# A change to a kernel

A Trainium2 kernel in Tile. Each change is traced through the code before it is run; then its result is given, and at the end why.

## The inputs

From the reference program:

~~~python
D_MODEL = 2048
BATCH = 1
SEQ = 128
DEPTH = 1
DEC_BATCH = 1
DEC_SEQ = 512
PAST_LEN = 128
GRID_W = 64
H_A = 16
HEAD_A = 64
W_A = H_A * HEAD_A
H_B = 16
W_B = 1024
BLK_B = W_B // H_B
CONV_W = 4
CONV_PAD_L = 2
CONV_PAD_R = CONV_W - 1 - CONV_PAD_L
LORA_DEC = 96
LORA_ICLR = 96
LORA_VRES = 64
LRU_C = 8.0
RMS_EPS = 1e-6
GN_EPS = 64e-5
N_IN = 4 * W_A + 2 * W_B + 2 * D_MODEL
SPLITS = (W_A, 2 * W_A, 3 * W_A, 4 * W_A, 4 * W_A + W_B, 4 * W_A + 2 * W_B, 4 * W_A + 2 * W_B + D_MODEL)
kernel_name = 'bidir_rwkv7_rglru_prefix_diffusion_step'
_drawn_inputs = setup_inputs
def setup_inputs(seed: int = 0) -> dict:
    key = jax.random.key(seed)
    ks = iter(jax.random.split(key, 48))
    L, D = DEPTH, D_MODEL
    def nrm(shape, s):
        return jax.random.normal(next(ks), shape, jnp.float32) * s
    def uni(shape, lo, hi):
        return jax.random.uniform(next(ks), shape, jnp.float32, lo, hi)
    inp = {}
    inp['x_prompt'] = nrm((BATCH, SEQ, D), 1.0)
    inp['x_sample'] = nrm((DEC_BATCH, DEC_SEQ, D), 1.0)
    inp['c'] = nrm((DEC_BATCH, D), 1.0)
    inp['state_rwkv'] = nrm((DEC_BATCH, L, 2, H_A, HEAD_A, HEAD_A), 0.5)
    inp['state_lru'] = nrm((DEC_BATCH, L, 2, W_B), 0.5)
    inp['c_ctx'] = nrm((D,), 1.0)
    inp['norm_g'] = 1.0 + nrm((L, D), 0.1)
    inp['ada_w'] = nrm((L, D, 3 * D), 0.5 * D ** -0.5)
    inp['ada_b'] = nrm((L, 3 * D), 0.02)
    inp['w_in'] = nrm((L, D, N_IN), D ** -0.5)
    inp['mu_rkv'] = uni((L, 3, W_A), 0.0, 1.0)
    inp['dec_w0'] = uni((L, 2, W_A), -3.0, 1.0)
    inp['dec_w1'] = nrm((L, 2, D, LORA_DEC), D ** -0.5)
    inp['dec_w2'] = nrm((L, 2, LORA_DEC, W_A), 0.5 * LORA_DEC ** -0.5)
    inp['iclr_w0'] = nrm((L, 2, W_A), 0.5)
    inp['iclr_w1'] = nrm((L, 2, D, LORA_ICLR), D ** -0.5)
    inp['iclr_w2'] = nrm((L, 2, LORA_ICLR, W_A), 0.5 * LORA_ICLR ** -0.5)
    inp['vres_w0'] = nrm((L - 1, W_A), 0.5)
    inp['vres_w1'] = nrm((L - 1, D, LORA_VRES), D ** -0.5)
    inp['vres_w2'] = nrm((L - 1, LORA_VRES, W_A), 0.5 * LORA_VRES ** -0.5)
    inp['k_k'] = 0.85 + nrm((L, W_A), 0.05)
    inp['k_a'] = 1.0 + nrm((L, W_A), 0.05)
    inp['r_k'] = nrm((L, H_A, HEAD_A), 0.1)
    inp['lnx_g'] = 1.0 + nrm((L, W_A), 0.1)
    inp['lnx_b'] = nrm((L, W_A), 0.02)
    inp['w_out_a'] = nrm((L, W_A, D), W_A ** -0.5)
    inp['conv_w'] = nrm((L, CONV_W, W_B), CONV_W ** -0.5)
    inp['conv_b'] = nrm((L, W_B), 0.02)
    inp['gr_w'] = nrm((L, 2, H_B, BLK_B, BLK_B), BLK_B ** -0.5)
    inp['gr_b'] = nrm((L, 2, W_B), 0.02)
    inp['gi_w'] = nrm((L, 2, H_B, BLK_B, BLK_B), BLK_B ** -0.5)
    inp['gi_b'] = nrm((L, 2, W_B), 0.02)
    a_root = uni((L, 2, W_B), 0.9, 0.999) ** (1.0 / LRU_C)
    inp['lru_lambda'] = jnp.log(a_root) - jnp.log1p(-a_root)
    inp['w_out_b'] = nrm((L, W_B, D), W_B ** -0.5)
    inp['w_out'] = nrm((L, D, D), D ** -0.5)
    inp['final_g'] = 1.0 + nrm((D,), 0.1)
    return inp
def setup_inputs(seed=0):
    import zlib
    import numpy as np
    out = dict(_drawn_inputs(seed))
    spreads = {}
    factors = {'state_rwkv': 6.058,
     'lnx_g': 5.235,
     'lnx_b': 29.386,
     'gr_b': 8.0,
     'gi_b': 7.472,
     'state_lru': 2.947}
    for name, (base, spread) in spreads.items():
        noise = np.random.default_rng([zlib.crc32(name.encode()), seed]).standard_normal(out[name].shape)
        drawn = base * np.exp(spread * noise) if base else spread * noise
        out[name] = __import__('jax').numpy.asarray(drawn.astype(out[name].dtype))
    for name, factor in factors.items():
        out[name] = (out[name] * factor).astype(out[name].dtype)
    return out
~~~

## The kernel

This version passes the check below. Parts that the changes do not touch are left out, as marked.

~~~python
from contextlib import ExitStack
import math
import numpy as np
import concourse.bass as bass
import concourse.tile as tile
from concourse import mybir
from concourse._compat import with_exitstack
F32 = mybir.dt.float32
F32R = mybir.dt.float32r
AF = mybir.ActivationFunctionType
ALU = mybir.AluOpType
PSUM = bass.MemoryType.PSUM
DRAM = bass.MemoryType.DRAM
P = 128
D = 2048
KT = D // P
WA = 1024
NT = WA // P
TS = 512
TP = 128
T = TS + TP
HT = T // 2
CH = 64
NC = T // CH
LR = 96
SLOT = 660
RMS_EPS = 1e-6
GN_EPS = 64e-5
DECAY = math.exp(-0.5)
PAR = ["mu0", "mu1", "mu2", "k_k", "k_a", "r_k", "lnx_g", "lnx_b", "cw0", "cw1", "cw2", "cw3", "conv_b",
       "dw0", "dw1", "iw0", "iw1", "grb0", "grb1", "gib0", "gib1", "lam0", "lam1", "h00", "h01"]
NPAR = len(PAR)
C_ID, C_ONE, C_BLK, C_MSK, C_SEL, C_SCAN = 0, 128, 256, 384, 640, 642
C_END = C_SCAN + T
HB = CH // 2
NB = 4 * NC
def _consts():
    c = np.zeros((P, C_END), np.float32)
    p = np.arange(P)
    j = (p % CH)[:, None]
    t = np.arange(CH)[None, :]
    c[:, C_ID:C_ID + P] = np.eye(P)
    c[:, C_ONE:C_ONE + P] = 1.0
    c[:, C_BLK:C_BLK + P] = (p[:, None] // CH == p[None, :] // CH)
    c[:, C_MSK:C_MSK + 256] = np.concatenate([j < t, j <= t, j > t, j >= t], 1)
    c[:, C_SEL:C_SEL + 2] = p[:, None] % 32 == np.arange(2)[None, :]
    c[:, C_SCAN:C_SCAN + T] = np.arange(T)[None, :] % CH != 0
    return c
# ... lines 49 to 53 left out
    def wtiles(w, m):
        k, n = w.shape
        return w.reshape(k // (8 * P), 8, P, n // m, m).transpose(3, 0, 2, 1, 4).reshape(n // m, k // (8 * P), P, 8 * m)
# ... lines 57 to 83 left out
OUTS = {"y_out": (KT, P, T), "s_out": (NT, P, 2, CH), "h_out": (P, 2, NT)}
@with_exitstack
def step_kernel(ctx: ExitStack, tc: tile.TileContext, xt, w_in, w_a, w_b, w_o, lw1, lw2, ada_w, ada_b, cond, gains,
                par, gw, s0, cst, y_out, s_out, h_out):
    nc = tc.nc
    V, S, G, PE = nc.vector, nc.scalar, nc.gpsimd, nc.tensor
    ctx.enter_context(tc.manual_schedule())
    keep = ctx.enter_context(tc.tile_pool(name="keep", bufs=1))
    wpool = ctx.enter_context(tc.tile_pool(name="wpool", bufs=3))
    dram = ctx.enter_context(tc.tile_pool(name="dram", bufs=1, space=DRAM))
    pp = ctx.enter_context(tc.tile_pool(name="pp", bufs=2, space=PSUM))
    pr = ctx.enter_context(tc.tile_pool(name="pr", bufs=4, space=PSUM))
    def ps2():
        return pp.tile([P, 2, 512], F32, tag="pj", name="pj")
    def ps1():
        return pr.tile([P, 512], F32, tag="rw", name="rw")
    c = keep.tile([P, C_END], F32, name="c")
    nc.sync.dma_start(c, cst)
    ident, ones, blk = c[:, C_ID:C_ID + P], c[:, C_ONE:C_ONE + P], c[:, C_BLK:C_BLK + P]
    sel = c[:, C_SEL:C_SEL + 2]
    smask = c[:, C_SCAN:C_SCAN + T]
    pt = keep.tile([P, NPAR, NT], F32, name="pt")
    gn = keep.tile([P, 2, KT], F32, name="gn")
    adb = keep.tile([P, 3, KT], F32, name="adb")
    mod = keep.tile([P, 3, KT, 2], F32, name="mod")
    hfin = keep.tile([P, 2, NT], F32, name="hfin")
    epsr = keep.tile([P, 2], F32, name="epsr")
    dv = keep.tile([P, 19, NT], F32, name="dv")
    sp4 = keep.tile([P, 2, NT], F32, name="sp4")
    sp4n = keep.tile([P, 2, NT], F32, name="sp4n")
    def pc(name, i):
        k = PAR.index(name)
        return pt[:, k, i:i + 1]
    def dc(k, i):
        return dv[:, k, i:i + 1]
    def derive(pool):
# ... lines 120 to 127 left out
        t0, t1, t2 = (pool.tile([P, 2, NT], F32, name=f"t{k}") for k in range(3))
# ... lines 129 to 138 left out
        V.tensor_tensor(t2, t2, t0, ALU.mult)
        V.tensor_scalar(t1, lam, -4.0, 0.0, ALU.mult, ALU.max)
        V.tensor_scalar(t2, t2, 8.0, None, ALU.mult)
        V.tensor_tensor(sp4, t1, t2, ALU.add)
        V.tensor_scalar(sp4n, sp4, -1.0, None, ALU.mult)
    side, waiting = [], []
    pace = [0.0, 1.0]
    def later(n, fn):
        waiting.append([n, fn])
    def advance():
        for w in waiting:
            w[0] -= 1
        for w in [w for w in waiting if w[0] <= 0]:
            waiting.remove(w)
            w[1]()
    def tick():
        advance()
        pace[0] += pace[1]
        while pace[0] >= 1.0:
            pace[0] -= 1.0
            while side:
                try:
                    next(side[0])
                    break
                except StopIteration:
                    side.pop(0)
    def drain():
        while side:
            try:
                next(side[0])
            except StopIteration:
                side.pop(0)
            advance()
        while waiting:
            advance()
    stream = []
    def add(ap, nk):
        r = []
        for h in range(nk // 8):
            for q in range(2):
                stream.append((ap[h], q))
                r.append(len(stream) - 1)
        return r
# ... lines 182 to 187 left out
    M_AFTER = 2
    hosts, nm = [], 0
    for i in range(NT):
        n = 3 if i < NT - 1 else 2 * KT - nm - M_AFTER
        seq = [("m", nm + k) for k in range(n)]
        nm += n
        if i < NT - 1:
            seq += [("r", i + 1), ("k", i + 1), ("v", i + 1)]
        seq += [("ga", i)]
        hosts.append(seq)
    off = {"r": 0, "k": NT, "v": 2 * NT, "ga": 3 * NT, "m": 6 * NT}
    order = [(q, 0) for q in "rkv"] + [h for s in hosts for h in s] + [("m", 2 * KT - M_AFTER + k) for k in range(M_AFTER)]
    for n, i in order:
        jobs[n, i] = add(w_in[off[n] + i], 16)
# ... lines 202 to 208 left out
    def fetch(j):
        while pos[0] < min(j, len(stream)):
            ap, q = stream[pos[0]]
            if q == 0:
                r = wpool.tile([P, 8 * P], F32, tag="wr", name="wr")
                nc.sync.dma_start(r, ap)
                raws[pos[0]] = raws[pos[0] + 1] = r
            pos[0] += 1
    def split(j):
        while pos[1] < min(j, len(stream)):
            k = pos[1]
            r = raws.pop(k)[:, 4 * P * stream[k][1]:4 * P * (stream[k][1] + 1)]
            h = wpool.tile([P, 4 * P], F32R, tag="wh", name="wh")
            lo = wpool.tile([P, 4 * P], F32R, tag="wl", name="wl")
            S.activation(h, r, AF.Copy)
            V.tensor_tensor(lo, r, h.bitcast(F32), ALU.subtract)
            parts[k] = (h, lo)
            pos[1] += 1
    def piece(j, xs, hs, k0, nk, ticks=True):
        fetch(j + 6)
        split(j + 3)
        h, lo = parts.pop(j)
        for q in range(4):
            k = k0 + q
            xh, xl = xs[k]
            wh, wl = h[:, q * P:(q + 1) * P], lo[:, q * P:(q + 1) * P]
            for a, (w, x) in enumerate(((wh, xh), (wh, xl), (wl, xh))):
                for s in range(2):
                    PE.matmul(hs[s][:, :HT], w, x[:, s * HT:(s + 1) * HT],
                              start=(k == 0 and a == 0), stop=(k == nk - 1 and a == 2))
            if ticks and q % 2:
                tick()
    def product(key, xs):
        js = jobs[key]
        ps = ps2()
        for n, j in enumerate(js):
            piece(j, xs, [ps[:, 0], ps[:, 1]], 4 * n, 4 * len(js))
        return ps
    def halves(t):
        return t[:, :T].rearrange("p (a b) -> p a b", a=2)
    def chunks(t, n=CH):
        return t[:, :T].rearrange("p (c n) -> p c n", n=n)
    xs = []
    for k in range(KT):
        xs.append((keep.tile([P, T], F32R, name=f"xh{k}"), keep.tile([P, T], F32R, name=f"xl{k}")))
    mstack = ExitStack()
    sc = mstack.enter_context(tc.tile_pool(name="cpool", bufs=1)).tile([P, KT, 32], F32, name="sc")
    def modulation(third, n, pool, bufs, ps):
        pm = ps()
        for g in range(4):
            wt = pool.tile([P, 4, 512], F32, tag="adaw", name="adaw", bufs=bufs)
            nc.sync.dma_start(wt, ada_w[third, n, g].rearrange("p (q c) -> p q c", q=4))
            yield
            for q in range(4):
                PE.matmul(pm[32 * q:32 * q + 32, :], sc[:, 4 * g + q], wt[:, q], start=(g == 0), stop=(g == 3),
                          skip_group_check=True, tile_position=(0, 32 * q))
        ms = pool.tile([P, 512], F32, tag="ms", name="ms", bufs=2)
        S.activation(ms, pm, AF.Copy)
        yield
        pq = ps()
        for b in range(4):
            PE.matmul(pq[:, 2 * b:2 * b + 2], ms[:, P * b:P * (b + 1)], sel, start=True, stop=True)
        bias = adb[:, third, 4 * n:4 * n + 4].unsqueeze(2).to_broadcast([P, 4, 2])
        V.tensor_tensor(mod[:, third, 4 * n:4 * n + 4], pq[:, 0:8].rearrange("p (b s) -> p b s", s=2), bias, ALU.add)
    hid_raw = []
    with tc.tile_pool(name="start", bufs=1) as st:
        ct = st.tile([P, KT, 2], F32, name="ct")
        nc.sync.dma_start(ct, cond)
        xr = st.tile([P, KT, T], F32, name="xr")
# ... lines 278 to 286 left out
        for k in range(KT):
            sq = st.tile([P, T], F32, tag="sq", name="sq", bufs=2)
# ... lines 289 to 291 left out
        rstd = st.tile([P, T], F32, name="rstd")
# ... lines 293 to 297 left out
        derive(st)
        acc = [ps2(), ps2(), None]
        acc = [[a[:, 0], a[:, 1]] for a in acc[:2]]
        acc.append([ps1(), ps1()])
        for n in range(4):
            fetch(6 * (n // 2) + 6)
            for third in range(2):
                for _ in modulation(third, n, st, 3, ps1):
                    pass
            kn = slice(4 * n, 4 * n + 4)
            V.tensor_scalar(mod[:, 1, kn], mod[:, 1, kn], 1.0, None, ALU.add)
            V.tensor_tensor(mod[:, 1, kn], mod[:, 1, kn], gn[:, 0, kn].unsqueeze(2).to_broadcast([P, 4, 2]), ALU.mult)
# ... lines 310 to 317 left out
    thl = [[dram.tile([P, T], F32, name=f"thl{i}_{w}") for w in range(4)] for i in range(NT)]
    yad = [dram.tile([P, T], F32, name=f"yad{i}") for i in range(NT)]
    ybd = [dram.tile([P, T], F32, name=f"ybd{i}") for i in range(NT)]
    thm = [dram.tile([P, T], F32, name=f"thm{i}") for i in range(2 * KT)]
    early = {}
    with tc.tile_pool(name="lru", bufs=1) as lp:
        def slot(name):
            return lp.tile([P, SLOT], F32, tag="ls", name=name, bufs=20)
        w2 = lp.tile([LR, 4, WA], F32, name="w2")
# ... lines 327 to 343 left out
        def lora(i):
            for w in range(4):
                th = slot("th")
                for s in range(2):
                    p_ = ps1()
                    PE.matmul(p_[:, :HT], w2[:, w, i * P:(i + 1) * P], hid[w][:LR, s * HT:(s + 1) * HT],
                              start=True, stop=True)
                    S.activation(th[:, s * HT:(s + 1) * HT], p_[:, :HT], AF.Tanh, scale=0.5, bias=dc(9 + w, i))
                later(2, lambda w=w, th=th: nc.sync.dma_start(thl[i][w], th[:, :T]))
                yield
        def lru(i, xb, sg):
            o1 = TS + 3
            gwt = lp.tile([P, 4, P], F32, tag="gwt", name="gwt", bufs=2)
# ... lines 357 to 411 left out
        def gates():
            for n in range(4):
                yield from modulation(2, n, lp, 2, ps1)
                yield
        pace[1] = 1.2
        for i in range(NT):
            side.append(lora(i))
            xb = slot("xb")
            o1 = TS + 3
            G.memset(xb[:, 0:2], 0.0)
# ... lines 422 to 430 left out
            V.scalar_tensor_tensor(halves(sg), halves(sg), 1.0, ps[:, :, :HT], ALU.add, ALU.mult)
            side.append(lru(i, xb, sg))
            if i == 1:
                side.append(gates())
        pace[1] = 2.0
        early["r"] = product(("r", 0), xs)
        drain()
        nc.sync.dma_start(h_out, hfin)
    mstack.close()
    mpool = ctx.enter_context(tc.tile_pool(name="mpool", bufs=1))
    scr = [[[dram.tile([4, NC, HB, HB], F32, name=f"scr{i}_{d}_{w}") for w in range(3)] for d in range(2)]
           for i in range(2)]
    with tc.tile_pool(name="rwkv", bufs=1) as rp:
        def slot(name):
            return rp.tile([P, SLOT], F32, tag="rs", name=name, bufs=11)
        def mixed(q, i):
            ps = early.pop("rkv"[q], None) if i == 0 else None
            if ps is None:
                ps = product(("rkv"[q], i), xs)
            z = slot("z")
            zr = z[:, :528].rearrange("p (r n) -> p r n", n=66)
            zp = z[:, 528:658]
            G.memset(zr[:, :, 0:1], 0.0)
            G.memset(zr[:, :, 65:66], 0.0)
            G.memset(zp[:, 0:1], 0.0)
            G.memset(zp[:, 129:130], 0.0)
            S.activation(zr[:, 0:5, 1:65], ps[:, 0, :HT].rearrange("p (r n) -> p r n", n=64), AF.Copy)
            S.activation(zr[:, 5:8, 1:65], ps[:, 1, :192].rearrange("p (r n) -> p r n", n=64), AF.Copy)
            S.activation(zp[:, 1:129], ps[:, 1, 192:HT], AF.Copy)
            o = slot("rkv"[q])
            S.activation(halves(o), ps[:, :, :HT], AF.Copy, scale=dc(q, i))
            s = slot("sh")
            sv = chunks(s)
            V.tensor_tensor(sv[:, 0:8], zr[:, :, 0:64], zr[:, :, 2:66], ALU.add)
            V.tensor_tensor(sv[:, 1:8], sv[:, 1:8], zr[:, 0:7, 1:65], ALU.add)
            V.tensor_tensor(sv[:, 0:7], sv[:, 0:7], zr[:, 1:8, 1:65], ALU.add)
            V.tensor_tensor(s[:, TS:T], zp[:, 0:128], zp[:, 2:130], ALU.add)
            V.scalar_tensor_tensor(o[:, :TS], s[:, :TS], dc(3 + q, i), o[:, :TS], ALU.mult, ALU.add)
            V.scalar_tensor_tensor(o[:, TS:T], s[:, TS:T], dc(6 + q, i), o[:, TS:T], ALU.mult, ALU.add)
            return o
        gate_a = {}
        mask = [c[:, C_MSK + P * d:C_MSK + P * (d + 1)].rearrange("p (a t) -> p a t", a=2) for d in range(2)]
        qm = [rp.tile([P, NC, CH], F32, name=f"qm{d}") for d in range(2)]
        xn, xi = (rp.tile([P, HB, HB], F32, name=n) for n in ("xn", "xi"))
        for t in (*qm, xn, xi):
            G.memset(t, 0.0)
        NV = 64 + NB
        def hd(e):
            return slice(CH * e, CH * e + CH)
        def rwkv(i, r, k, v):
            th = []
            def load(d):
                for w in (d, 2 + d):
                    t = slot("th")
                    nc.sync.dma_start(t[:, :T], thl[i][w])
                    th.append(t)
            load(0)
            nk = slot("nk")
            V.tensor_scalar(nk[:, :T], k[:, :T], dc(18, i), None, ALU.mult)
            q = slot("q")
            S.activation(q[:, :T], nk[:, :T], AF.Square)
            yield
            yield
            pq = [ps1(), ps1()]
            for s in range(2):
                PE.matmul(pq[s][:, :HT], blk, q[:, s * HT:(s + 1) * HT], start=True, stop=True)
            for s in range(2):
                S.activation(q[:, s * HT:(s + 1) * HT], pq[s][:, :HT], AF.Sqrt)
            pcs = rp.tile([P, 8, 4], F32, tag="pcs", name="pcs", bufs=1)
            vc = rp.tile([P, NC, CH], F32, tag="vc", name="vc", bufs=1)
            st4s = [rp.tile([P, NC, 2, 2, CH], F32, tag=f"st4{d}", name="st4") for d in range(2)]
            rbs = [rp.tile([P, NC, CH], F32, tag=f"rb{d}", name="rb") for d in range(2)]
            toks = [rp.tile([P, NC, 2, CH], F32, tag=f"tok{d}", name="tok") for d in range(2)]
            ats = [None, None]
            bks = [None, None]
            kd_ = [None, None]
            kds = [None]
            def decay(d):
                t = th[2 * d]
                V.tensor_scalar(t[:, :T], t[:, :T], 1.0, None, ALU.add)
                cum = slot("cum")
                ca, cb = cum[:, :T], t[:, :T]
                if d:
                    ca, cb = ca[:, ::-1], cb[:, ::-1]
                V.tensor_tensor_scan(ca, smask, cb, 0.0, ALU.mult, ALU.add)
                th[2 * d] = cum
            def powers(d):
                cum = th[2 * d]
                pw = slot("pw")
                pv_ = pw[:, :NC * 65].rearrange("p (c n) -> p c n", n=65)
                pin = pv_[:, :, 1:65] if d == 0 else pv_[:, :, 0:64]
                pex = pv_[:, :, 0:64] if d == 0 else pv_[:, :, 1:65]
                G.memset(pv_[:, :, 0:1] if d == 0 else pv_[:, :, 64:65], 1.0)
                S.activation(pin, chunks(cum), AF.Exp, scale=-0.5 * DECAY)
                S.activation(cum[:, :T], cum[:, :T], AF.Exp, scale=0.5 * DECAY)
                pe_ = pv_[:, :, 64] if d == 0 else pv_[:, :, 0]
                if d == 0:
                    G.tensor_copy(pcs[:, :, 0], pe_[:, 0:8])
                    G.tensor_copy(pcs[:, 0:2, 2], pe_[:, 8:10])
                else:
                    G.tensor_copy(pcs[:, :, 1], pe_[:, 7::-1])
                    G.tensor_copy(pcs[:, 0:2, 3], pe_[:, 9:7:-1])
                return pin, pex
            def keys(d):
                t = th[2 * d + 1]
                kd = slot("kd")
                V.tensor_scalar(kd[:, :T], t[:, :T], 1.0, dc(17, i), ALU.subtract, ALU.mult)
                V.scalar_tensor_tensor(kd[:, :T], kd[:, :T], 1.0, k[:, :T], ALU.add, ALU.mult)
                V.scalar_tensor_tensor(t[:, :T], t[:, :T], 1.0, nk[:, :T], ALU.add, ALU.mult)
                kd_[d] = kd
            def over(d, e):
                if e == 0:
                    bks[d] = rp.tile([P, NC, 2, CH], F32, tag="bk", name="bk", bufs=1)
                sl, cum = hd(e), th[2 * d]
                V.scalar_tensor_tensor(bks[d][sl, :, e], chunks(th[2 * d + 1])[sl], -0.5, chunks(cum)[sl], ALU.mult,
                                       ALU.mult)
                V.tensor_tensor(bks[d][sl, :, 1 - e], chunks(kd_[d])[sl], chunks(cum)[sl], ALU.mult)
            def decayed(d, e, pin, pex):
                sl = hd(e)
                V.tensor_tensor(st4s[d][sl, :, e, 0], chunks(nk)[sl], pex[sl], ALU.mult)
                V.tensor_tensor(st4s[d][sl, :, e, 1], chunks(r)[sl], pin[sl], ALU.mult)
            def pairs(d, n0):
                nn = min(4, NC - n0)
                st4, bk = st4s[d], bks[d]
                pa, pb = ps1(), ps1()
                for n in range(n0, n0 + nn):
                    x = P * (n - n0)
                    for e in range(2):
                        sl, so = hd(e), hd(1 - e)
                        rhs = st4[sl, n, e].rearrange("p a t -> p (a t)")
                        PE.matmul(pa[sl, x:x + P], bk[sl, n, e], rhs, start=True, stop=True)
                        PE.matmul(pb[so, x:x + P], bk[sl, n, 1 - e], rhs, start=True, stop=True)
                m = nn * P
                mb = mask[d].unsqueeze(1).to_broadcast([P, nn, 2, CH])
                pav = pa[:, :m].rearrange("p (c a t) -> p c a t", a=2, t=CH)
                V.tensor_tensor(chunks(ats[d])[:, n0:n0 + nn], pav[:, :, 0], mb[:, :, 0], ALU.mult)
                V.tensor_tensor(rbs[d][:, n0:n0 + nn], pav[:, :, 1], mb[:, :, 1], ALU.mult)
                for e in range(2):
                    so = hd(1 - e)
                    V.tensor_tensor(st4[so, n0:n0 + nn, e],
                                    pb[so, :m].rearrange("p (c a t) -> p c a t", a=2, t=CH), mb[so], ALU.mult)
            def turned(d, n0):
                pt_ = [ps1(), ps1()]
                for n in range(n0, n0 + 5):
                    for e in range(2):
                        y = CH * (n - n0)
                        PE.transpose(pt_[e][:, y:y + CH], bks[d][hd(e), n].rearrange("p a t -> p (a t)"),
                                     ident[hd(e), hd(e)])
                for e in range(2):
                    S.activation(toks[d][:, n0:n0 + 5, e], pt_[e][:, :HT].rearrange("p (c t) -> p c t", t=CH), AF.Copy)
            decay(0)
            yield
            pv = [ps1(), ps1()]
            for n in range(NC):
                o = pv[n // 5]
                x = CH * (n % 5)
                for e in range(2):
                    PE.matmul(o[hd(1 - e), x:x + CH], v[hd(e), n * CH:(n + 1) * CH], ident[hd(e), hd(e)], start=True,
                              stop=True)
            for s in range(2):
                S.activation(vc[:, 5 * s:5 * s + 5], pv[s][:, :HT].rearrange("p (c n) -> p c n", n=CH), AF.Copy)
            pin, pex = powers(0)
            V.tensor_scalar(q[:, :T], q[:, :T], 1e-12, None, ALU.max)
            V.reciprocal(q[:, :T], q[:, :T])
            yield
            V.tensor_tensor(nk[:, :T], nk[:, :T], q[:, :T], ALU.mult)
            yield
            keys(0)
            yield
            decayed(0, 0, pin, pex)
            decayed(0, 1, pin, pex)
            load(1)
            yield
            over(0, 0)
            over(0, 1)
            kds[0] = kd_[0]
            yield
            sa = scr[i % 2]
            for d in range(2):
                ats[d] = slot("at")
                pairs(d, 0)
                if d == 0:
                    decay(1)
                yield
                turned(d, 0)
                if d == 0:
                    pin, pex = powers(1)
                yield
                pairs(d, 4)
                if d == 0:
                    keys(1)
                yield
                turned(d, 5)
                if d == 0:
                    decayed(1, 0, pin, pex)
                yield
                pairs(d, 8)
                if d == 0:
                    decayed(1, 1, pin, pex)
                yield
                def send(d=d):
                    for e in range(2):
                        for b in range(2):
                            p0 = CH * e + HB * b
                            nc.sync.dma_start(sa[d][0][2 * e + b].rearrange("n r c -> r n c"),
                                              chunks(ats[d])[p0:p0 + HB, :, HB * b:HB * (b + 1)])
                later(1, send)
                if d == 0:
                    over(1, 0)
                    over(1, 1)
                    V.tensor_tensor(kds[0][:, :T], kds[0][:, :T], kd_[1][:, :T], ALU.add)
                    V.scalar_tensor_tensor(kds[0][:, :T], kds[0][:, :T], pc("r_k", i), r[:, :T], ALU.mult, ALU.mult)
                    yield
                    yield
            yield
            nc.sync.dma_start(xn[0:NB], sa[0][0].rearrange("g n r c -> (g n) r c"))
            nc.sync.dma_start(xi[64:NV], sa[1][0].rearrange("g n r c -> (g n) r c"))
            yield
            yield
            S.activation(xn[64:NV], xi[64:NV].rearrange("p t j -> p j t"), AF.Copy)
            S.activation(xi[0:NV], xn[0:NV].rearrange("p j t -> p t j"), AF.Copy)
            yield
            for j in range(1, HB - 1):
                m = HB - 1 - j
                t = rp.tile([P, 240], F32, tag="tmp", name="tmp", bufs=1)[:NV, :m * j].rearrange("p (t s) -> p t s", s=j)
                V.tensor_tensor(t, xn[:NV, j, j + 1:].unsqueeze(2).to_broadcast([NV, m, j]),
                                xi[:NV, j, :j].unsqueeze(1).to_broadcast([NV, m, j]), ALU.mult)
                V.tensor_tensor(xi[:NV, j + 1:, :j], xi[:NV, j + 1:, :j], t, ALU.add)
                if j % 5 == 0:
                    yield
            G.memset(xi[:NV].rearrange("p t s -> p (t s)")[:, ::HB + 1], 1.0)
            S.activation(xn[:NV], xi[:NV].rearrange("p t s -> p s t"), AF.Copy)
            yield
            for d in range(2):
# ... lines 665 to 710 left out
            sc_ = rp.tile([P, 4, CH], F32, tag="sc", name="sc_", bufs=2)
            nc.sync.dma_start(sc_[:, 0:2], s0[i])
            G.memset(sc_[:, 2:4], 0.0)
            def values(s):
                svt = rp.tile([P, 4, 2, CH], F32, tag="sv", name="svt", bufs=2)
                for e in range(2):
                    G.tensor_copy(svt[hd(1 - e), 0, e], vc[hd(1 - e), s])
                    G.tensor_copy(svt[hd(1 - e), 1, e], vc[hd(1 - e), 7 - s])
                    if s < 2:
                        G.tensor_copy(svt[hd(1 - e), 2, e], vc[hd(1 - e), 8 + s])
                        G.tensor_copy(svt[hd(1 - e), 3, e], vc[hd(1 - e), 9 - s])
                return svt
# ... lines 723 to 726 left out
            for s in range(8):
# ... lines 728 to 734 left out
                for x in range(np_):
                    for e in range(2):
                        PE.matmul(py[hd(e), x * CH:(x + 1) * CH], svt[:, x, e], st4s[x % 2][:, ch[x], e, 1],
                                  start=(x == 0), stop=False, skip_group_check=True)
                xt_ = rp.tile([P, 4, CH], F32, tag="xt", name="xt_", bufs=2)
                S.activation(xt_[:, :np_], px[:, :np_ * CH].rearrange("p (a n) -> p a n", n=CH), AF.Copy)
                if s < 7:
                    svn = values(s + 1)
# ... lines 743 to 765 left out
                if s < 7:
                    so_ = rp.tile([P, 4, CH], F32, tag="sc", name="sc_", bufs=2)
# ... lines 768 to 786 left out
                elif s == 1:
                    V.tensor_tensor(yc[:, 9:7:-1], yc[:, 9:7:-1], pys[:, 2:4], ALU.add)
                yield
            yield
            pm, pb = [ps1(), ps1()], [ps1(), ps1()]
            for s in range(2):
                PE.matmul(pm[s][:, :HT], blk, ysum[:, s * HT:(s + 1) * HT], start=True, stop=True)
                PE.matmul(pb[s][:, :HT], blk, kds[0][:, s * HT:(s + 1) * HT], start=True, stop=True)
            sq = slot("gsq")
            for s in range(2):
                h = slice(s * HT, (s + 1) * HT)
                V.scalar_tensor_tensor(ysum[:, h], pm[s][:, :HT], -1.0 / CH, ysum[:, h], ALU.mult, ALU.add)
                V.tensor_tensor(v[:, h], v[:, h], pb[s][:, :HT], ALU.mult)
            S.activation(sq[:, :T], ysum[:, :T], AF.Square)
            yield
            yield
            pm = [ps1(), ps1()]
            for s in range(2):
                PE.matmul(pm[s][:, :HT], blk, sq[:, s * HT:(s + 1) * HT], start=True, stop=True)
            for s in range(2):
                S.activation(sq[:, s * HT:(s + 1) * HT], pm[s][:, :HT], AF.Sqrt, scale=1.0 / CH, bias=epsr[:, 1:2])
            yield
            V.reciprocal(sq[:, :T], sq[:, :T])
            yield
            V.scalar_tensor_tensor(ysum[:, :T], ysum[:, :T], pc("lnx_g", i), sq[:, :T], ALU.mult, ALU.mult)
            V.scalar_tensor_tensor(ysum[:, :T], ysum[:, :T], pc("lnx_b", i), v[:, :T], ALU.add, ALU.add)
            while i not in gate_a:
                yield
            ga = gate_a.pop(i)
            V.scalar_tensor_tensor(ysum[:, :T], ysum[:, :T], 0.5, ga[:, :T], ALU.mult, ALU.mult)
            later(2, lambda: nc.sync.dma_start(yad[i], ysum[:, :T]))
        def merge_gate(j):
            ps = product(("m", j), xs)
            t = mpool.tile([P, T], F32, tag="g", name="g")
            S.activation(halves(t), ps[:, :, :HT], AF.Tanh, scale=0.5)
            later(2, lambda: nc.sync.dma_start(thm[j], t))
        pace[:] = [0.0, 1.25]
        rkv = {q: mixed(n, 0) for n, q in enumerate("rkv")}
        for i in range(NT):
            side.append(rwkv(i, rkv["r"], rkv["k"], rkv["v"]))
            nxt = {}
            for n, j in hosts[i]:
                if n in "rkv":
                    nxt[n] = mixed("rkv".index(n), j)
                elif n == "m":
                    merge_gate(j)
                else:
                    ps = product((n, j), xs)
                    t = slot("ga")
# ... lines 836 to 840 left out
    with tc.tile_pool(name="outp", bufs=1) as op:
        ab_ = {}
        def branches():
            for n, src in (("b", ybd), ("a", yad)):
                for i in range(NT):
                    t = op.tile([P, T], F32, tag="yr", name="yr", bufs=4)
                    nc.sync.dma_start(t, src[i])
                    h, lo = op.tile([P, T], F32R, name=f"y{n}h{i}"), op.tile([P, T], F32R, name=f"y{n}l{i}")
                    S.activation(h, t, AF.Copy)
                    V.tensor_tensor(lo, t, h.bitcast(F32), ALU.subtract)
                    ab_[n, i] = (h, lo)
                    yield
        pace[:] = [0.0, 1.0]
        side.append(branches())
        for k in range(M_AFTER):
            merge_gate(2 * KT - M_AFTER + k)
        drain()
        for n in range(KT):
            ta, tb = (op.tile([P, T], F32, tag="yr", name="thx", bufs=4) for _ in range(2))
# ... lines 860 to 869 left out
    with tc.tile_pool(name="fin", bufs=1) as fp:
        gh = fp.tile([P, KT, 2], F32, name="gh")
        V.tensor_scalar(gh, mod[:, 2], 0.5, None, ALU.mult)
        out = []
        acc = fp.tile([P, T], F32, name="acc")
        for n in range(KT):
            o = fp.tile([P, T], F32, name=f"o{n}")
# ... lines 877 to 883 left out
            else:
                t = fp.tile([P, T], F32, tag="fsq", name="fsq", bufs=2)
# ... lines 886 to 891 left out
        rs = fp.tile([P, T], F32, name="rs")
# ... lines 893 to 897 left out
def kernel(**inputs):
# ... lines 899 to 902 left out
    args = {k: nc.dram_tensor(k, a.shape, mybir.dt.from_np(a.dtype), kind="ExternalInput").ap()
            for k, a in arrays.items()}
    args.update({k: nc.dram_tensor(k, s, F32, kind="ExternalOutput").ap() for k, s in OUTS.items()})
# ... lines 906 to 914 left out
~~~

## The check

Each version is built for the chip and then run in the instruction-level simulator with its race detector on. The run must end, and the outputs must be finite and agree with the reference within bounds. A version can fail by a data race, a semaphore race, a deadlock, NaN or inf, wrong values, a read of memory that it has not written, or a refusal by the build. The simulator fills memory that was never written with NaN and refuses most reads of bytes that still belong to an earlier tile. Tile gives a tile its slot at its first write; tiles of one tag take their slots in the order in which the code first writes them, while other ready work may be reordered; a deadlock over slots is found when the kernel is built.

## Change 1, to the kernel above

~~~diff
--- before.py
+++ after.py
@@ -23,6 +23,7 @@
 CH = 64
 NC = T // CH
 LR = 96
+PACE = 0.55
 SLOT = 660
 RMS_EPS = 1e-6
 GN_EPS = 64e-5
@@ -141,7 +142,7 @@
         V.tensor_scalar(t2, t2, 8.0, None, ALU.mult)
         V.tensor_tensor(sp4, t1, t2, ALU.add)
         V.tensor_scalar(sp4n, sp4, -1.0, None, ALU.mult)
-    side, waiting = [], []
+    side, back, waiting = [], [], []
     pace = [0.0, 1.0]
     def later(n, fn):
         waiting.append([n, fn])
@@ -151,24 +152,25 @@
         for w in [w for w in waiting if w[0] <= 0]:
             waiting.remove(w)
             w[1]()
+    def step(queue):
+        while queue:
+            try:
+                next(queue[0])
+                return
+            except StopIteration:
+                queue.pop(0)
     def tick():
-        advance()
         pace[0] += pace[1]
         while pace[0] >= 1.0:
             pace[0] -= 1.0
-            while side:
-                try:
-                    next(side[0])
-                    break
-                except StopIteration:
-                    side.pop(0)
+            advance()
+            step(side)
+            step(back)
     def drain():
-        while side:
-            try:
-                next(side[0])
-            except StopIteration:
-                side.pop(0)
+        while side or back:
             advance()
+            step(side)
+            step(back)
         while waiting:
             advance()
     stream = []
@@ -189,12 +191,14 @@
     hosts, nm = [], 0
     for i in range(NT):
         n = 3 if i < NT - 1 else 2 * KT - nm - M_AFTER
-        seq = [("m", nm + k) for k in range(n)]
-        nm += n
+        seq = [("ga", i - 1)] if i else []
+        seq += [("m", nm + k) for k in range(2)]
         if i < NT - 1:
             seq += [("r", i + 1), ("k", i + 1), ("v", i + 1)]
-        seq += [("ga", i)]
+        seq += [("m", nm + k) for k in range(2, n)]
+        nm += n
         hosts.append(seq)
+    hosts[-1].append(("ga", NT - 1))
     off = {"r": 0, "k": NT, "v": 2 * NT, "ga": 3 * NT, "m": 6 * NT}
     order = [(q, 0) for q in "rkv"] + [h for s in hosts for h in s] + [("m", 2 * KT - M_AFTER + k) for k in range(M_AFTER)]
     for n, i in order:
@@ -210,7 +214,7 @@
         while pos[0] < min(j, len(stream)):
             ap, q = stream[pos[0]]
             if q == 0:
-                r = wpool.tile([P, 8 * P], F32, tag="wr", name="wr")
+                r = wpool.tile([P, 8 * P], F32, tag="wr", name="wr", bufs=2)
                 nc.sync.dma_start(r, ap)
                 raws[pos[0]] = raws[pos[0] + 1] = r
             pos[0] += 1
@@ -225,7 +229,7 @@
             parts[k] = (h, lo)
             pos[1] += 1
     def piece(j, xs, hs, k0, nk, ticks=True):
-        fetch(j + 6)
+        fetch(j + 4)
         split(j + 3)
         h, lo = parts.pop(j)
         for q in range(4):
@@ -236,7 +240,7 @@
                 for s in range(2):
                     PE.matmul(hs[s][:, :HT], w, x[:, s * HT:(s + 1) * HT],
                               start=(k == 0 and a == 0), stop=(k == nk - 1 and a == 2))
-            if ticks and q % 2:
+            if ticks:
                 tick()
     def product(key, xs):
         js = jobs[key]
@@ -413,7 +417,7 @@
             for n in range(4):
                 yield from modulation(2, n, lp, 2, ps1)
                 yield
-        pace[1] = 1.2
+        pace[1] = 0.6
         for i in range(NT):
             side.append(lora(i))
             xb = slot("xb")
@@ -432,7 +436,7 @@
             side.append(lru(i, xb, sg))
             if i == 1:
                 side.append(gates())
-        pace[1] = 2.0
+        pace[1] = 1.0
         early["r"] = product(("r", 0), xs)
         drain()
         nc.sync.dma_start(h_out, hfin)
@@ -442,7 +446,7 @@
            for i in range(2)]
     with tc.tile_pool(name="rwkv", bufs=1) as rp:
         def slot(name):
-            return rp.tile([P, SLOT], F32, tag="rs", name=name, bufs=11)
+            return rp.tile([P, SLOT], F32, tag="rs", name=name, bufs=13)
         def mixed(q, i):
             ps = early.pop("rkv"[q], None) if i == 0 else None
             if ps is None:
@@ -477,14 +481,24 @@
         NV = 64 + NB
         def hd(e):
             return slice(CH * e, CH * e + CH)
-        def rwkv(i, r, k, v):
+        ready = {}
+        def load(i, d):
             th = []
-            def load(d):
-                for w in (d, 2 + d):
-                    t = slot("th")
-                    nc.sync.dma_start(t[:, :T], thl[i][w])
-                    th.append(t)
-            load(0)
+            for w in (d, 2 + d):
+                t = slot("th")
+                nc.sync.dma_start(t[:, :T], thl[i][w])
+                th.append(t)
+            return th
+        def cumulate(t, d):
+            V.tensor_scalar(t[:, :T], t[:, :T], 1.0, None, ALU.add)
+            cum = slot("cum")
+            ca, cb = cum[:, :T], t[:, :T]
+            if d:
+                ca, cb = ca[:, ::-1], cb[:, ::-1]
+            V.tensor_tensor_scan(ca, smask, cb, 0.0, ALU.mult, ALU.add)
+            return cum
+        def normed(i, k):
+            th = load(i, 0)
             nk = slot("nk")
             V.tensor_scalar(nk[:, :T], k[:, :T], dc(18, i), None, ALU.mult)
             q = slot("q")
@@ -496,6 +510,20 @@
                 PE.matmul(pq[s][:, :HT], blk, q[:, s * HT:(s + 1) * HT], start=True, stop=True)
             for s in range(2):
                 S.activation(q[:, s * HT:(s + 1) * HT], pq[s][:, :HT], AF.Sqrt)
+            yield
+            th[0] = cumulate(th[0], 0)
+            yield
+            V.tensor_scalar(q[:, :T], q[:, :T], 1e-12, None, ALU.max)
+            for s in range(2):
+                h = slice(s * HT, (s + 1) * HT)
+                V.reciprocal(q[:, h], q[:, h])
+                yield
+            V.tensor_tensor(nk[:, :T], nk[:, :T], q[:, :T], ALU.mult)
+            ready[i] = (nk, th)
+        def rwkv(i, r, k, v):
+            while i not in ready:
+                yield
+            nk, th = ready.pop(i)
             pcs = rp.tile([P, 8, 4], F32, tag="pcs", name="pcs", bufs=1)
             vc = rp.tile([P, NC, CH], F32, tag="vc", name="vc", bufs=1)
             st4s = [rp.tile([P, NC, 2, 2, CH], F32, tag=f"st4{d}", name="st4") for d in range(2)]
@@ -505,15 +533,6 @@
             bks = [None, None]
             kd_ = [None, None]
             kds = [None]
-            def decay(d):
-                t = th[2 * d]
-                V.tensor_scalar(t[:, :T], t[:, :T], 1.0, None, ALU.add)
-                cum = slot("cum")
-                ca, cb = cum[:, :T], t[:, :T]
-                if d:
-                    ca, cb = ca[:, ::-1], cb[:, ::-1]
-                V.tensor_tensor_scan(ca, smask, cb, 0.0, ALU.mult, ALU.add)
-                th[2 * d] = cum
             def powers(d):
                 cum = th[2 * d]
                 pw = slot("pw")
@@ -536,8 +555,10 @@
                 kd = slot("kd")
                 V.tensor_scalar(kd[:, :T], t[:, :T], 1.0, dc(17, i), ALU.subtract, ALU.mult)
                 V.scalar_tensor_tensor(kd[:, :T], kd[:, :T], 1.0, k[:, :T], ALU.add, ALU.mult)
+                kd_[d] = kd
+            def rates(d):
+                t = th[2 * d + 1]
                 V.scalar_tensor_tensor(t[:, :T], t[:, :T], 1.0, nk[:, :T], ALU.add, ALU.mult)
-                kd_[d] = kd
             def over(d, e):
                 if e == 0:
                     bks[d] = rp.tile([P, NC, 2, CH], F32, tag="bk", name="bk", bufs=1)
@@ -549,23 +570,25 @@
                 sl = hd(e)
                 V.tensor_tensor(st4s[d][sl, :, e, 0], chunks(nk)[sl], pex[sl], ALU.mult)
                 V.tensor_tensor(st4s[d][sl, :, e, 1], chunks(r)[sl], pin[sl], ALU.mult)
-            def pairs(d, n0):
+            def pairs(d, n0, first, second):
                 nn = min(4, NC - n0)
                 st4, bk = st4s[d], bks[d]
-                pa, pb = ps1(), ps1()
+                pa, pb = ps1() if first else None, ps1() if second else None
                 for n in range(n0, n0 + nn):
                     x = P * (n - n0)
                     for e in range(2):
-                        sl, so = hd(e), hd(1 - e)
-                        rhs = st4[sl, n, e].rearrange("p a t -> p (a t)")
-                        PE.matmul(pa[sl, x:x + P], bk[sl, n, e], rhs, start=True, stop=True)
-                        PE.matmul(pb[so, x:x + P], bk[sl, n, 1 - e], rhs, start=True, stop=True)
+                        rhs = st4[hd(e), n, e].rearrange("p a t -> p (a t)")
+                        if first:
+                            PE.matmul(pa[hd(e), x:x + P], bk[hd(e), n, e], rhs, start=True, stop=True)
+                        if second:
+                            PE.matmul(pb[hd(1 - e), x:x + P], bk[hd(e), n, 1 - e], rhs, start=True, stop=True)
                 m = nn * P
                 mb = mask[d].unsqueeze(1).to_broadcast([P, nn, 2, CH])
-                pav = pa[:, :m].rearrange("p (c a t) -> p c a t", a=2, t=CH)
-                V.tensor_tensor(chunks(ats[d])[:, n0:n0 + nn], pav[:, :, 0], mb[:, :, 0], ALU.mult)
-                V.tensor_tensor(rbs[d][:, n0:n0 + nn], pav[:, :, 1], mb[:, :, 1], ALU.mult)
-                for e in range(2):
+                if first:
+                    pav = pa[:, :m].rearrange("p (c a t) -> p c a t", a=2, t=CH)
+                    V.tensor_tensor(chunks(ats[d])[:, n0:n0 + nn], pav[:, :, 0], mb[:, :, 0], ALU.mult)
+                    V.tensor_tensor(rbs[d][:, n0:n0 + nn], pav[:, :, 1], mb[:, :, 1], ALU.mult)
+                for e in range(2 if second else 0):
                     so = hd(1 - e)
                     V.tensor_tensor(st4[so, n0:n0 + nn, e],
                                     pb[so, :m].rearrange("p (c a t) -> p c a t", a=2, t=CH), mb[so], ALU.mult)
@@ -578,7 +601,15 @@
                                      ident[hd(e), hd(e)])
                 for e in range(2):
                     S.activation(toks[d][:, n0:n0 + 5, e], pt_[e][:, :HT].rearrange("p (c t) -> p c t", t=CH), AF.Copy)
-            decay(0)
+            def send(d):
+                for e in range(2):
+                    for b in range(2):
+                        p0 = CH * e + HB * b
+                        nc.sync.dma_start(sa[d][0][2 * e + b].rearrange("n r c -> r n c"),
+                                          chunks(ats[d])[p0:p0 + HB, :, HB * b:HB * (b + 1)])
+            sa = scr[i % 2]
+            pin, pex = powers(0)
+            keys(0)
             yield
             pv = [ps1(), ps1()]
             for n in range(NC):
@@ -589,74 +620,66 @@
                               stop=True)
             for s in range(2):
                 S.activation(vc[:, 5 * s:5 * s + 5], pv[s][:, :HT].rearrange("p (c n) -> p c n", n=CH), AF.Copy)
-            pin, pex = powers(0)
-            V.tensor_scalar(q[:, :T], q[:, :T], 1e-12, None, ALU.max)
-            V.reciprocal(q[:, :T], q[:, :T])
-            yield
-            V.tensor_tensor(nk[:, :T], nk[:, :T], q[:, :T], ALU.mult)
-            yield
-            keys(0)
-            yield
+            rates(0)
             decayed(0, 0, pin, pex)
+            yield
             decayed(0, 1, pin, pex)
-            load(1)
+            th += load(i, 1)
             yield
             over(0, 0)
             over(0, 1)
             kds[0] = kd_[0]
             yield
-            sa = scr[i % 2]
-            for d in range(2):
-                ats[d] = slot("at")
-                pairs(d, 0)
-                if d == 0:
-                    decay(1)
-                yield
-                turned(d, 0)
-                if d == 0:
-                    pin, pex = powers(1)
-                yield
-                pairs(d, 4)
-                if d == 0:
-                    keys(1)
-                yield
-                turned(d, 5)
-                if d == 0:
-                    decayed(1, 0, pin, pex)
-                yield
-                pairs(d, 8)
-                if d == 0:
-                    decayed(1, 1, pin, pex)
-                yield
-                def send(d=d):
-                    for e in range(2):
-                        for b in range(2):
-                            p0 = CH * e + HB * b
-                            nc.sync.dma_start(sa[d][0][2 * e + b].rearrange("n r c -> r n c"),
-                                              chunks(ats[d])[p0:p0 + HB, :, HB * b:HB * (b + 1)])
-                later(1, send)
-                if d == 0:
-                    over(1, 0)
-                    over(1, 1)
-                    V.tensor_tensor(kds[0][:, :T], kds[0][:, :T], kd_[1][:, :T], ALU.add)
-                    V.scalar_tensor_tensor(kds[0][:, :T], kds[0][:, :T], pc("r_k", i), r[:, :T], ALU.mult, ALU.mult)
-                    yield
-                    yield
-            yield
+            ats[0] = slot("at")
+            pairs(0, 0, True, True)
+            yield
+            turned(0, 0)
+            th[2] = cumulate(th[2], 1)
+            yield
+            pairs(0, 4, True, True)
+            pin, pex = powers(1)
+            yield
+            turned(0, 5)
+            keys(1)
+            yield
+            pairs(0, 8, True, True)
+            rates(1)
+            yield
+            later(1, lambda: send(0))
+            decayed(1, 0, pin, pex)
+            yield
+            decayed(1, 1, pin, pex)
+            yield
+            over(1, 0)
+            over(1, 1)
             nc.sync.dma_start(xn[0:NB], sa[0][0].rearrange("g n r c -> (g n) r c"))
+            yield
+            ats[1] = slot("at")
+            for n0 in (0, 4, 8):
+                pairs(1, n0, True, False)
+                yield
+            send(1)
+            V.tensor_tensor(kds[0][:, :T], kds[0][:, :T], kd_[1][:, :T], ALU.add)
+            V.scalar_tensor_tensor(kds[0][:, :T], kds[0][:, :T], pc("r_k", i), r[:, :T], ALU.mult, ALU.mult)
+            yield
             nc.sync.dma_start(xi[64:NV], sa[1][0].rearrange("g n r c -> (g n) r c"))
-            yield
+            pairs(1, 0, False, True)
+            yield
+            turned(1, 0)
             yield
             S.activation(xn[64:NV], xi[64:NV].rearrange("p t j -> p j t"), AF.Copy)
             S.activation(xi[0:NV], xn[0:NV].rearrange("p j t -> p t j"), AF.Copy)
             yield
+            rest = [lambda: turned(1, 5), lambda: pairs(1, 4, False, True), lambda: pairs(1, 8, False, True)]
             for j in range(1, HB - 1):
                 m = HB - 1 - j
                 t = rp.tile([P, 240], F32, tag="tmp", name="tmp", bufs=1)[:NV, :m * j].rearrange("p (t s) -> p t s", s=j)
                 V.tensor_tensor(t, xn[:NV, j, j + 1:].unsqueeze(2).to_broadcast([NV, m, j]),
                                 xi[:NV, j, :j].unsqueeze(1).to_broadcast([NV, m, j]), ALU.mult)
                 V.tensor_tensor(xi[:NV, j + 1:, :j], xi[:NV, j + 1:, :j], t, ALU.add)
-                if j % 5 == 0:
+                if j % 3 == 0:
+                    if rest and j % 6 == 3:
+                        rest.pop(0)()
                     yield
             G.memset(xi[:NV].rearrange("p t s -> p (t s)")[:, ::HB + 1], 1.0)
             S.activation(xn[:NV], xi[:NV].rearrange("p t s -> p s t"), AF.Copy)
@@ -736,7 +759,7 @@
                     for e in range(2):
                         PE.matmul(py[hd(e), x * CH:(x + 1) * CH], svt[:, x, e], st4s[x % 2][:, ch[x], e, 1],
                                   start=(x == 0), stop=False, skip_group_check=True)
-                xt_ = rp.tile([P, 4, CH], F32, tag="xt", name="xt_", bufs=2)
+                xt_ = rp.tile([P, 4, CH], F32, tag="xt", name="xt_", bufs=1)
                 S.activation(xt_[:, :np_], px[:, :np_ * CH].rearrange("p (a n) -> p a n", n=CH), AF.Copy)
                 if s < 7:
                     svn = values(s + 1)
@@ -787,11 +810,13 @@
                 elif s == 1:
                     V.tensor_tensor(yc[:, 9:7:-1], yc[:, 9:7:-1], pys[:, 2:4], ALU.add)
                 yield
+            back.append(norm(i, ysum, kds[0], v))
+        def norm(i, ysum, kds, v):
             yield
             pm, pb = [ps1(), ps1()], [ps1(), ps1()]
             for s in range(2):
                 PE.matmul(pm[s][:, :HT], blk, ysum[:, s * HT:(s + 1) * HT], start=True, stop=True)
-                PE.matmul(pb[s][:, :HT], blk, kds[0][:, s * HT:(s + 1) * HT], start=True, stop=True)
+                PE.matmul(pb[s][:, :HT], blk, kds[:, s * HT:(s + 1) * HT], start=True, stop=True)
             sq = slot("gsq")
             for s in range(2):
                 h = slice(s * HT, (s + 1) * HT)
@@ -806,8 +831,10 @@
             for s in range(2):
                 S.activation(sq[:, s * HT:(s + 1) * HT], pm[s][:, :HT], AF.Sqrt, scale=1.0 / CH, bias=epsr[:, 1:2])
             yield
-            V.reciprocal(sq[:, :T], sq[:, :T])
-            yield
+            for s in range(2):
+                h = slice(s * HT, (s + 1) * HT)
+                V.reciprocal(sq[:, h], sq[:, h])
+                yield
             V.scalar_tensor_tensor(ysum[:, :T], ysum[:, :T], pc("lnx_g", i), sq[:, :T], ALU.mult, ALU.mult)
             V.scalar_tensor_tensor(ysum[:, :T], ysum[:, :T], pc("lnx_b", i), v[:, :T], ALU.add, ALU.add)
             while i not in gate_a:
@@ -820,14 +847,20 @@
             t = mpool.tile([P, T], F32, tag="g", name="g")
             S.activation(halves(t), ps[:, :, :HT], AF.Tanh, scale=0.5)
             later(2, lambda: nc.sync.dma_start(thm[j], t))
-        pace[:] = [0.0, 1.25]
-        rkv = {q: mixed(n, 0) for n, q in enumerate("rkv")}
+        pace[:] = [0.0, PACE]
+        rkv = {}
+        for n, q in enumerate("rkv"):
+            rkv[q] = mixed(n, 0)
+            if q == "k":
+                back.append(normed(0, rkv[q]))
         for i in range(NT):
             side.append(rwkv(i, rkv["r"], rkv["k"], rkv["v"]))
             nxt = {}
             for n, j in hosts[i]:
                 if n in "rkv":
                     nxt[n] = mixed("rkv".index(n), j)
+                    if n == "k":
+                        back.append(normed(j, nxt[n]))
                 elif n == "m":
                     merge_gate(j)
                 else:
@@ -850,7 +883,7 @@
                     V.tensor_tensor(lo, t, h.bitcast(F32), ALU.subtract)
                     ab_[n, i] = (h, lo)
                     yield
-        pace[:] = [0.0, 1.0]
+        pace[:] = [0.0, 0.5]
         side.append(branches())
         for k in range(M_AFTER):
             merge_gate(2 * KT - M_AFTER + k)
~~~

### Trace

1. The hunks, in order.
- `PACE = 0.55` is a new constant.
- A `back` queue and `step` are added. `tick` calls `advance`, `step(side)` and `step(back)` per paced step, and `drain` empties both queues.
- `hosts`: ("ga", i-1) leads host i, and ("ga", NT-1) is appended last.
- `wr` gets `bufs=2` (was the pool's 3). In `piece`, `fetch(j + 6)` becomes `fetch(j + 4)`, with a tick per q.
- Paces become 0.6 and 1.0 in the lru phase, and 0.5 in outp.
- Tag "rs" goes from 11 to 13 slots.
- `load`, `cumulate` and `normed` leave `rwkv`; `ready` hands over nk and th.
- `keys` loses its last line to `rates`. `pairs` gains `first`/`second`. `send` is hoisted and the body reordered, with `rest` run inside the inversion loop.
- `xt` goes from 2 slots to 1. `norm` becomes its own generator on `back`. `normed` is queued after each k.

2. Queues. `normed` stores `ready[i] = (nk, th)`, and `rwkv` spins on `while i not in ready`. `norm(i)` spins on `gate_a`. Can the two block each other? The ticks come from the host's products. `ga` for i-1 is the first product of host i, so a blocked `back` is released after that product, before the k of that host queues another `normed`. Nothing cyclic is visible, given a final `drain` after the last `ga`. Lines 836 to 840, which fill `gate_a` and may call `drain`, are left out and are not guessed at.

3. Names and indices. `load(i, 0)` returns two tiles and `th[0]` becomes cum. `powers(0)` reads th[0] and `keys(0)` reads th[1]. `rates(0)` then overwrites th[1], after kd was taken from it. `th += load(i, 1)` gives th[2] and th[3], and `cumulate(th[2], 1)` comes before `powers(1)`. `over(1, …)` reads th[3] after `rates(1)` and cum after its second Exp. nk is normalised before `ready[i]` is set. The values match the old arithmetic.

4. `sa` traffic. `later(1, lambda: send(0))` is queued in step k. In the next paced step `advance()` runs before `step(side)`, so the send is written ahead of `nc.sync.dma_start(xn[0:NB], …)`, which comes two yields later. `send(1)` is called directly, a yield before the xi load. Tile orders the DRAM write and read by its semaphores. Closed by `advance()` preceding `step(side)`.

5. `pairs` in halves. With `first` only, matmuls read `st4[hd(e), n, e]` and write pa. With `second` only, VectorE writes `st4[so, …, e]` with so = hd(1-e), the other partition half. A later `second` therefore does not disturb operands of an earlier one. `rest` pops at j = 3, 9 and 15 and empties its three entries before j = 30, so all of `st4` and `toks` is written before the unseen d loop. `bk` has one slot: `turned(0,5)` and `pairs(0,8,…)` stand before `over(1,0)`. That holds.

6. "rs" slots. Take a tick where `rwkv(i+1)` is at its `load` and `norm(i)` is running. Live are r, k, v, nk, cum, th1, kd, th2, th3 = 9. ysum, the old v and gsq make 12, and a `ga` makes 13. pw has had its last reader, `decayed(0,1)`, just before. At `powers(1)`: r, k, v, nk, kd, th3, at, cum, pw = 9, plus the same 3 and `ga`, is 13 again. At the next host's v: r', k', v', z, sh, cum, th1, nk = 8, plus v, kd and ysum, is 11. This fits, tightly, as far as the printed lines show; ysum and yields in lines 665 to 786 are unseen.

7. "rw" banks (4). `norm` takes four within one step and reads them all in that step. `normed` takes two likewise. `norm(i)` reaches its four while `rwkv(i+1)` is near step 2, which holds no bank over a yield. Whether the s loop holds banks over a yield while `normed` takes two depends on left-out lines. `xt_` with one slot: its readers in step s are written before the write in s+1, so ScalarE/PE order and the release suffice.

8. `wr` with 2 slots, steady state. One tile serves pieces 2n and 2n+1. At odd piece j-1, `fetch(j+3)` reaches index j+2, while `split` has by then covered index j in the previous piece's call. Tile j/2 still has index j+1 open, and tile j/2+1 is new: two live. The steady state closes with the new look-ahead.

9. Is there any other caller of `fetch`? Yes, in the "start" pool and untouched: `fetch(6 * (n // 2) + 6)`. At n = 0 this is `fetch(6)`. With pos[0] at 0 (its initial value and lines 182 to 187 and 202 to 208 are left out, but nothing printed fetches earlier), indices 0, 2 and 4 have q == 0, so three `wr` tiles are written by three `nc.sync.dma_start(r, ap)`. With three slots these fitted exactly. With two, the third DMA must wait until tile 0 is released, which needs the splits of indices 0 and 1.

10. Who issues those splits, and where? `split` is called only from `piece`, and the first `piece` can stand only in lines 310 to 317 or later, after `for _ in modulation(third, n, st, 3, ps1)` has been exhausted for both thirds. That loop issues `nc.sync.dma_start(wt, ada_w[…])` on the same sync queue, behind the third `wr` DMA. By the Trainium skill's DMA page, semaphore waits are held by the issuing sequencer before dispatch, so a waiting DMA stops the ones behind it.

11. The cycle, with the order as written under `tc.manual_schedule()`:
- DMA of wr tile 2 waits for `S.activation(h, r, AF.Copy)` and the VectorE subtract of pieces 0 and 1.
- Those stand on ScalarE behind `S.activation(ms, pm, AF.Copy)` of modulation. The Trainium skill's PSUM page calls ScalarE's queue strict FIFO.
- That activation waits for the matmuls over `wt`.
- `wt` waits for its DMA, queued behind wr tile 2.

This closes on itself. It would open if the scheduler moved the `wt` loads ahead of the blocked DMA. `manual_schedule` and the code's habit of delaying stores with `later(2, …)` point to queues kept in written order.

12. Does the same happen at n = 2? `fetch(12)` comes after pieces up to 5. `fetch(9)` had reached index 8, and `split(8)` covers up to 7. Index 10 adds one tile beside the tile of 8 and 9: two live. Only the first call over-commits.

13. Weighing. The recast rwkv, its hand-over through `ready`, and the slot counts of "rs" close on the printed lines. The one fault is the reduced `wr` ring against the unchanged opening `fetch(6)`: three first writes for two slots, with the release behind work that needs the same sync queue. It would be met at the build as a slot deadlock, before any value is computed. The remaining doubt is a possible reordering of ready loads, and the unseen start of `pos`. Forecast: deadlock.

Verdict before the run: it deadlocks (chance of passing: 22 in 100).

### Result

The version deadlocked.

~~~text
DeadlockException: Deadlock detected!
Tile wr_270 (needed by I-271, InstDMACopy from kernel.py::218) is waiting for a slot of tag 'wr' (without tag= or offset=, a tile's tag is its name) of pool 'wpool' (bufs=2); all of that tag's slots are held by wr_266, wr_268.
If the tiles on a line above must be live at the same time, raise bufs= for their tag or give some of them another tag.
  line 939, in kernel: with tile.TileContext(nc) as tc:
~~~

## Trying a fix

Step 9 found this: wr_266 and wr_268 are the tiles of stream indices 0 and 2, and wr_270 (I-271) is index 4's, written by the opening `fetch(6)` into `bufs=2`. That call must keep to the new look-ahead of four.

~~~diff
--- before.py
+++ after.py
@@ -305,5 +305,5 @@
         acc.append([ps1(), ps1()])
         for n in range(4):
-            fetch(6 * (n // 2) + 6)
+            fetch(6 * (n // 2) + 4)
             for third in range(2):
                 for _ in modulation(third, n, st, 3, ps1):
~~~

`fetch(4)` writes only the tiles of indices 0 and 2. Index 4 is left to `fetch(j + 4)` at piece 1, after piece 0 has split indices 0 and 1. At n = 2 `fetch(10)` likely adds no tile. No space is added. The risk is a second fault hidden by the first: the 13 "rs" slots are full at two points, "rw" has 4 banks, and the left-out gate and state-loop lines are unseen. Chance of passing: 70 in 100.

The patched version passed the check.

The run confirms that the build now finishes and the patched version passes the whole check; it was not run on a chip. The patch cures the fault. It gives up the load of the third `wr` tile ahead of the opening modulation, and the rest of the change stays. The forecast's view of `fetch(10)` at n = 2 is a reading of left-out lines, and no run tested that trip alone.

## Why change 1 failed

The rule comes from the message and the code: a first write that finds all slots of its tag held must wait for a release, and under `tc.manual_schedule()` that release must not depend on work queued behind the waiting write. Before the change, `fetch(6)` was protected by the pool's three slots. It needed no release from `piece`, so the `wt` loads behind it on the sync queue could go.

On a chip. The build stops while the instructions are being ordered, so no program exists and nothing reaches a chip.

The trace in hindsight. The forecast was right. Step 9 decided it by counting three first writes against two slots, and steps 10 and 11 gave the cycle. The doubts over reordering and the start of `pos` are settled as far as this result goes: the build found the deadlock.

Step 1 has one slip: the last line of `keys`, `kd_[d] = kd`, stays there, and what moves to `rates` is the update of `t` that stood before it. Step 3 reads the arithmetic rightly.

Step 12 rested partly on a guess that pieces up to 5 precede n = 2, since those lines are left out. Steps 2, 6 and 7 also lean on left-out lines. The failing run stopped before it could bear on them. The patched version leaves the `ga` order, the slot counts and the queues as the change wrote them, and it passes, so the hand-over through `gate_a` and the "rs" and "rw" rings hold in the check.

To carry over. When a change lowers `bufs` for a prefetched tag, recount the first writes of every call that prefetches it, including an opening call outside the edited loop. Add the tiles still held when the call is made. Where the sum passes `bufs`, see that the release the load waits for does not depend on work queued behind that load.
